# A change to a kernel

A Trainium2 kernel in raw Bass. Each change is traced through the code before it is run; then its result is given, and at the end why.

## The inputs

From the reference program:

~~~python
D_MODEL = 1024
BATCH = 1
SEQ = 512
DEPTH = 1
DEC_BATCH = 8
DEC_SEQ = 4
PAST_LEN = 2048
PAGE_SIZE = 128
HEAD_DIM = 64
N_MLSTM_HEADS = 8
N_NSA_HEADS = 8
N_KV_HEADS = 2
GQ = N_NSA_HEADS // N_KV_HEADS
MLSTM_W = N_MLSTM_HEADS * HEAD_DIM
NSA_W = N_NSA_HEADS * HEAD_DIM
MIX_WIDTH = MLSTM_W + NSA_W
KV_W = N_KV_HEADS * HEAD_DIM
MLSTM_CHUNK = 64
MLSTM_CONV = 4
CMP_BLOCK = 32
SEL_BLOCK = 64
SEL_TOPK = 16
WINDOW = 512
NSA_QBLOCK = 64
N_BUCKETS = 32
MAX_DISTANCE = 128
D_FF = 2688
FFN_CONV = 3
ALPHA = (2.0 * DEPTH) ** 0.25
BETA = (8.0 * DEPTH) ** -0.25
LN_EPS = 1e-5
IN_SIZES = (2 * MLSTM_W, MLSTM_W, MLSTM_W, N_MLSTM_HEADS, N_MLSTM_HEADS,
            NSA_W, KV_W, KV_W, KV_W, KV_W, KV_W, KV_W, 3 * N_NSA_HEADS)
IN_WIDTH = sum(IN_SIZES)
kernel_name = "hymba_mlstm_nsa_convffn_decode_step"
~~~

The reference program's inputs, by name, type and shape:

~~~text
x_prompt: float32 [1, 512, 1024]
x_sample: float32 [8, 4, 1024]
cache_nsa_kv: float32 [160, 128, 4, 2, 64]
cache_win_kv: float32 [8, 512, 2, 2, 64]
state_mlstm_c: float32 [8, 8, 64, 64]
state_mlstm_n: float32 [8, 8, 64]
state_mlstm_m: float32 [8, 8]
state_mlstm_conv: float32 [8, 3, 1024]
state_ffn_conv: float32 [8, 2, 5376]
page_table: int32 [8, 16]
w_in: float32 [1024, 3368]
b_in: float32 [3368]
mlstm_conv_w: float32 [4, 1024]
mlstm_conv_b: float32 [1024]
mlstm_norm_w: float32 [512]
nsa_pool_w: float32 [2, 32, 2]
rel_bias: float32 [32, 8]
w_out: float32 [1024, 1024]
ln1_w: float32 [1024]
ln1_b: float32 [1024]
w_up: float32 [1024, 5376]
b_up: float32 [5376]
ffn_conv_w: float32 [3, 5376]
ffn_conv_b: float32 [5376]
w_down: float32 [2688, 1024]
b_down: float32 [1024]
ln2_w: float32 [1024]
ln2_b: float32 [1024]
~~~

## The kernel

This version passes the check below. Parts that the changes do not touch are left out, as marked.

~~~python
import math
from contextlib import ExitStack
import numpy as np
import concourse.bass as bass
from concourse import mybir
F32 = mybir.dt.float32
F32R = mybir.dt.float32r
I32 = mybir.dt.int32
ALU = mybir.AluOpType
ACT = mybir.ActivationFunctionType
AX = mybir.AxisListType.X
D = 1024
KD = D // 128
T = 512
QT = T // 128
NB, TS = 8, 4
SG, GROUPS = 4, 2
ROWS = 32
NS = NB * TS
NT = T + NS
HALF = T // 2
H, HD = 8, 64
NG, GQ = 2, 4
ZT = 27
UP = 42
FT = UP // 2
# ... lines 27 to 31 left out
QUADS = PAGES // 4
SETS = 1 + QUADS
V_RING = 4
# ... lines 35 to 41 stand in the diff
WIN = 512
ALPHA = 2.0 ** 0.25
# ... lines 44 to 48 left out
Z_G, Z_NQ = 0, 1
Z_SK, Z_WK, Z_SV, Z_WV, Z_CK, Z_CV = 5, 6, 7, 8, 9, 10
Z_MQ, Z_MK, Z_MO, Z_MV = 11, 15, 19, 23
G_I, G_F, G_N = 0, 32, 64
def table(*widths):
    at, n = {}, 0
    for name, w in widths:
        at[name] = (n, w)
        n += w
# ... lines 58 to 64 stand in the diff
                  ("rowsel", 256))
NREL = 640
# ... lines 67 to 161 left out
def layer(nc, a):
    with ExitStack() as ctx:
        def sb(name, shape, dt=F32):
            return ctx.enter_context(nc.sbuf_tensor(name, shape, dt))
        def sem(name):
# ... lines 167 to 173 stand in the diff
                ("mixt", [128, KD, NT]),
                ("arena", [128, 11296]))]
        with ExitStack() as scope:
# ... lines 177 to 182 stand in the diff
        smem = sb("smem", [128, 2 * SCW])
        gfx = sb("gfx", [64, NT])
        gf = gfx[0:8, :]
        dsc = sb("dsc", [128, 1256])
# ... lines 187 to 195 left out
        s4 = sb("s4", [128, 32])
        var = sb("var", [128, 32])
        epsc = sb("epsc", [128, 1])
        sm = sb("sm", [128, 72])
        wpad = sb("wpad", [128, NG * (4 + 80 + 2 * CW)])
# ... lines 201 to 206 stand in the diff
            n, w = C128[name]
            return cst[:, n:n + w]
# ... lines 209 to 211 left out
        def vec(name, i, p0=0, p1=128):
            n = COL[name][0] + i
            return col[p0:p1, n:n + 1]
# ... lines 215 to 217 left out
        ident, causal, avg, ones = k128("ident"), k128("causal"), k128("avg"), k128("ones")
# ... lines 219 to 225 left out
        hm = dsc[:, 0:192].rearrange("p (n c) -> p n c", n=8)
        mc = dsc[:, 192:408].rearrange("p (n c) -> p n c", n=8)
# ... lines 228 to 234 stand in the diff
        rows = mixt[0:40, 0:4, :].rearrange("p k c -> p (k c)")[:, 0:2048].rearrange("p (s c) -> p s c", s=2)
# ... lines 236 to 239 left out
        def by_block(ap):
            return ap.rearrange("p (n c) -> p n c", c=128)
# ... lines 242 to 263 left out
        kcp = work[:, 3840:3856]
        mxs = work[:, 3856:3872].rearrange("p (n g) -> p n g", g=NG)
        den = work[:, 3872:3896]
        cmx = work[:, 3896:3904]
# ... lines 268 to 282 stand in the diff
        pages = arena[:, 8224:11296].rearrange("p (s c) -> p s c", s=PAGE_RING)
        vkey = arena[:, 8224:11296].rearrange("p (k s c) -> p k s c", k=6, s=SG)
        score = smem[:, :].rearrange("p (g c) -> p g c", g=GROUPS)
        pts = [k128("onehot")[:, 0:512], k128("maskw")]
# ... lines 287 to 299 left out
        st = sm[:, 40:56]
        gr = sm[:, 56:64]
        def wide(t, n=KD):
# ... lines 303 to 320 stand in the diff
        conv_done, silu_done = sem("conv_done"), sem("silu_done")
# ... lines 322 to 324 left out
        rel_sb, rel_out, tb_in = sem("rel_sb"), sem("rel_out"), sem("tb_in")
# ... lines 326 to 339 left out
        np_pv = sem("np_pv")
# ... lines 341 to 360 stand in the diff
        pg_used, nd_z, nd_qb, nd_pp, nd_pe = (sem(n) for n in ("pg_used", "nd_z", "nd_qb", "nd_pp", "nd_pe"))
# ... lines 362 to 375 left out
        def by_sequence(buf, n, width):
            at = buf.shape[2] - NB * width
            return buf[:, n % buf.shape[1], at:at + NB * width].rearrange("p (b t) -> p b t", b=NB)
        def bc(ap, n):
            return ap.unsqueeze(len(ap.shape)).broadcast_to(list(ap.shape) + [n])
# ... lines 381 to 383 left out
        I_OUT, I_UP, I_DOWN = ZT, ZT + KD, ZT + KD + UP
        def high(eng, out, src):
            return eng.activation(out, src, ACT.Copy)
        def low(eng, out, src, hi):
            return eng.tensor_tensor(out, src, hi.bitcast(F32), ALU.subtract)
# ... lines 389 to 452 left out
        def stream(eng, kind, part, issued, g, i, h):
            if h == 0 and g < GROUPS:
                done = ring_item(g, i, 1 if i < 0 else 3) + 1
# ... lines 456 to 475 left out
        def _(sp):
            def load_weights(i):
# ... lines 478 to 480 left out
                sp.dma_start(wring[:, i % RING, 0:width], w[n]).then_inc(w_land[i % RING], 16)
            for k in range(KD // 2):
                sp.dma_start(xt[:, 2 * k:2 * k + 2, :], a["xt"][:, 2 * k:2 * k + 2, :]).then_inc(xin[k], 16)
# ... lines 484 to 491 left out
            sp.wait_ge(consts, NCONST)
            for n in range(ZT):
# ... lines 494 to 497 left out
                if n == Z_CV + 2:
                    sp.wait_ge(z_dve, Z_CV)
                    sp.dma_start(a["out_zkv"], zt[:, Z_SK:Z_SK + 6, :]).then_inc(stored, 16)
                if n == Z_MO + 1:
                    sp.wait_ge(conv_done, 8)
# ... lines 503 to 508 stand in the diff
            sp.dma_start(ctv, a["ct"]).then_inc(sd_in, 16)
            sp.dma_start(ntv, a["nt"]).then_inc(sd_in, 16)
            sp.wait_ge(w_used, ZT)
            sp.dma_start(n0, a["n0"]).then_inc(sd_in, 16)
            for i in range(I_OUT, I_OUT + RING):
                load_weights(i)
            sp.wait_ge(ml_ce, QT)
            sp.dma_start(a["out_c_p"], carried[:, QT % 2]).then_inc(st_cp, 16)
            sp.wait_ge(sd_dve, 4)
            sp.dma_start(a["out_m_s"], s32[:, 24:32]).then_inc(stored, 16)
            sp.wait_ge(sd_cn, 4)
            sp.dma_start(a["out_c_s"], ctv).then_inc(st_cs, 16)
            sp.wait_ge(sd_end, 1)
            sp.dma_start(a["out_n_s"], n0).then_inc(st_n, 16)
            sp.wait_ge(sd_end, 2)
            sp.wait_ge(st_cs, 16)
            sp.wait_ge(stored, 64)
            sp.dma_start(a["out_win_s"], a["win"][:, TS:, :]).then_inc(stored, 16)
            sp.dma_start(hf, a["hf"]).then_inc(hist, 16)
            sp.wait_ge(np_mx, QT)
            for k in range(KD):
# ... lines 530 to 539 stand in the diff
                sp.wait_ge(s, 16)
        @block.gpsimd
        def _(pool):
# ... lines 543 to 590 left out
            for t in range(4):
                c3 = ctv[:, t, :].rearrange("p (b e) -> p b e", b=NB)
                pool.tensor_tensor(c3, c3, bc(scb[:, 8 * t:8 * t + 8], HD), ALU.mult).then_inc(sd_cm, 1)
            pool.wait_ge(st_cp, 16)
            pool.memset(scp, 0.0).then_inc(np_z, 1)
# ... lines 596 to 617 stand in the diff
                step(act, "act", ins)
            def constant(dst, name):
                act.dma_start(dst if name in ("ohp", "hm", "m0") else dst[tuple(slice(None) for _ in dst.shape)],
# ... lines 621 to 626 left out
            for k in range(KD):
                act.wait_ge(xin[k // 2], 16)
                high(act, arena_hi[:, k, :], xt[:, k, :]).then_inc(x_hi, 1)
# ... lines 630 to 633 left out
            def silu(n):
# ... lines 635 to 637 left out
                act.activation(zt[:, Z_MQ + n, T:NT].rearrange("p (b t) -> p b t", b=NB),
                               by_sequence(tq, n, 7)[:, :, 0:TS], ACT.Silu).then_inc(silu_done, 1)
            def conv_rows(m):
# ... lines 641 to 646 left out
                us = u[:, 515:571].rearrange("p (b t) -> p b t", b=NB)
# ... lines 648 to 652 left out
            def sigmoid_rows(n):
                if n == Z_G:
                    dst, src, b = gsig[:, :], q4[n % 2][G_N:G_N + 24], vec("b_in", n, G_N, G_N + 24)
                else:
                    dst, src, b = zt[:, n, :], q4[n % 2], vec("b_in", n)
# ... lines 658 to 683 left out
            def cmp_keys_t(p):
                t = bundle("cmp_keys", p)
                for g in range(NG):
                    q = slice(64 * g, 64 * g + 64)
                    for s in range(SG):
                        last = act.activation(kct[q, s].rearrange("p (u k c) -> p u k c", u=QUADS, k=4),
# ... lines 690 to 746 left out
            for n in range(ZT):
# ... lines 748 to 762 left out
                if n == Z_G:
                    act.wait_ge(g_pre, 1)
                    link(act.activation(lnb[:, :], gf, ACT.Abs))
                    link(act.activation(lnb[:, :], lnb[:, :], ACT.Exp, scale=-1.0))
# ... lines 767 to 774 stand in the diff
                for _, half in steps[2:]:
                    decode_half(*half)
            for i in range(QT + 1):
                n = 128 if i < QT else NS
                act.wait_ge(tok_t, 3 * i + 2)
                act.activation(tk[0:n, i, :], bank[5][0:n, :], ACT.Copy, scale=QS).then_inc(tok_k_ev, 1)
                act.wait_ge(tok_t, 3 * i + 3)
                act.activation(tkv[0:n, i, :, :].rearrange("p k c -> p (k c)"), bank[7][0:n, :],
                               ACT.Copy).then_inc(tok_k_ev, 1)
# ... lines 784 to 787 left out
            act.activation(var[:, :], var[:, :], ACT.Sqrt, bias=epsc[:, :], scale=1.0 / HD).then_inc(ml_sd, 1)
# ... lines 789 to 793 left out
            act.activation(at_sb, bank[4][0:32, 0:256], ACT.Copy).then_inc(sd_at, 1)
# ... lines 795 to 814 left out
            def probs_t(m):
# ... lines 816 to 818 left out
                for g in range(NG):
                    act.wait_ge(np_t, NG * m + g + 1)
                    act.activation(ptb[:, m % 2, g, 0:w], bank[4 + g][:, 0:w], ACT.Copy).then_inc(np_te, 1)
# ... lines 822 to 839 left out
            act.wait_ge(np_mx, QT)
# ... lines 841 to 847 stand in the diff
                act.wait_ge(ln_d, shifted_rows(base // KD, m))
                if m >= 2:
                    act.wait_ge(ln_a, (KD - 1) * (base // KD) + m - 1)
# ... lines 851 to 888 stand in the diff
                act.wait_ge(f_conv, 2 * i + 1)
                t = tf[:, 2 * i % 4, 0:560]
                act.activation(t, t, ACT.Gelu_apprx_tanh).then_inc(f_gelu, 1)
            def gated_hi(i):
                act.wait_ge(f_done, i + 1)
# ... lines 894 to 919 stand in the diff
                        gated_hi(n // 2 - 1)
            gated_hi(FT - 1)
            for m in range(KD):
                if m == 1:
                    shifted(1)
                    squared(KD, 0)
                for c in range(DOWN_PARTS):
                    i = I_DOWN + DOWN_PARTS * m + c
                    if i + 2 < len(ITEMS):
# ... lines 929 to 940 stand in the diff
                step(dve, "dve", ins)
            split_lo(dve, 0)
            for k in range(KD):
                dve.wait_ge(x_hi, k + 1)
                low(dve, xt_lo[:, k, :], xt[:, k, :], arena_hi[:, k, :]).then_inc(x_lo, 1)
# ... lines 946 to 969 left out
            def gates_in():
                dve.wait_ge(w_used, Z_G + 1)
                dve.wait_ge(gl_set, 2)
                for dst, p in ((gi, G_I), (gf, G_F)):
                    src, b = q4[Z_G % 2][p:p + 8], vec("b_in", Z_G, p, p + 8)
                    dve.tensor_scalar(dst[:, 0:T].rearrange("p (c t) -> p c t", c=2), src[:, :, 0:HALF], b, None, ALU.add)
                    last = dve.tensor_scalar(dst[:, T:NT], src[:, 1, HALF:HALF + NS], b, None, ALU.add)
# ... lines 977 to 1016 left out
            def sample_queries():
                dve.wait_ge(nd_z, 1)
                dve.wait_ge(z_dve, 4)
                for g in range(NG):
                    p = slice(64 * g, 64 * g + 64)
                    last = dve.tensor_copy(qb[p, :, 16 * g:16 * g + 16].rearrange("p b (j q) -> p b j q", j=GQ),
# ... lines 1023 to 1102 left out
            def to_mix(p):
                dve.wait_ge(nd_o, 2 * p + 2)
                for h in range(NG):
                    q = slice(64 * h, 64 * h + 64)
                    last = dve.tensor_copy(mixd[q, p].rearrange("p j (s q) -> p s j q", s=SG),
# ... lines 1108 to 1330 left out
            for t in range(4):
                last = dve.scalar_tensor_tensor(out=mixt[:, t, T:NT], in0=bank[4][:, 32 * t:32 * t + 32],
# ... lines 1333 to 1404 left out
            for k in range(KD):
                dve.wait_ge(m_hi, k + 1)
                low(dve, mixt_lo[:, k, :], mixt[:, k, :], arena_hi[:, k, :]).then_inc(m_lo, 1)
            def residual(base, m):
                t = xt[:, m, :]
                if base == 0:
                    if m == 0:
                        dve.wait_ge(xin2, 16 * KD)
# ... lines 1413 to 1420 stand in the diff
                dve.wait_ge(w_used, I_OUT + m + 1 if base == 0 else I_DOWN + DOWN_PARTS * (m + 1))
                t = xt[:, m, :]
                t2, p = t[:, 0:T].rearrange("p (c t) -> p c t", c=2), q4[m % 2]
                if base == 0 and m == 0:
                    dve.scalar_tensor_tensor(out=t2, in0=t2, scalar=ALPHA, in1=p[:, :, 0:HALF], op0=ALU.mult, op1=ALU.add)
                    dve.scalar_tensor_tensor(out=t[:, T:NT], in0=t[:, T:NT], scalar=ALPHA, in1=p[:, 1, HALF:HALF + NS],
                                             op0=ALU.mult, op1=ALU.add).then_inc(ln_d, 1)
                else:
# ... lines 1429 to 1470 stand in the diff
                residual(0, m)
                added(0, m)
# ... lines 1473 to 1480 stand in the diff
            def gate(i):
                dve.wait_ge(f_gelu, i + 1)
                dve.wait_ge(f_conv, 2 * i + 2)
                t1, t2 = tf[:, 2 * i % 4, :], tf[:, (2 * i + 1) % 4, :]
                s1, s2 = (by_sequence(tf, n, 6)[:, :, 0:TS] for n in (2 * i, 2 * i + 1))
                dve.tensor_tensor(zt[:, i, 0:T], t1[:, 0:T], t2[:, 0:T], ALU.mult)
# ... lines 1487 to 1526 stand in the diff
                    gate(n // 2 - 1)
                    if n >= 4:
                        gated_lo(n // 2 - 2)
# ... lines 1530 to 1538 stand in the diff
                    if i + 2 < len(ITEMS):
                        split_lo(dve, i + 2)
                added(KD, m)
# ... lines 1542 to 1556 stand in the diff
                for c in range(parts):
                    i = first + c
                    pe.wait_ge(w_lo, i + 1)
                    for k in range(kt):
                        kk = c * kt + k
                        if split is not None:
                            pe.wait_ge(split, kk + 1)
                        wh = whi[:, i % 2, 128 * k:128 * k + 128]
                        wl = wring_r[:, i % RING, 128 * k:128 * k + 128]
                        end = kk == parts * kt - 1
                        for n, (w, x) in enumerate(((wh, hi(kk)), (wh, lo(kk)), (wl, hi(kk)))):
                            pe.matmul(out[:, 0, 0:HALF], w, x[:, 0:HALF], start=(kk == 0 and n == 0),
                                      stop=(end and n == 2))
                            mm = pe.matmul(out[:, 1, 0:width - HALF], w, x[:, HALF:width],
                                           start=(kk == 0 and n == 0), stop=(end and n == 2))
                        if k == kt - 1:
                            mm.then_inc(w_used, 1)
                        for at, what, args in between:
                            if at == kk:
                                what(*args)
            def by_k(t):
                return lambda k: t[:, k, :]
# ... lines 1579 to 1592 left out
            def copied(*name):
# ... lines 1594 to 1957 left out
            def output(i, h, v, probs, start=False, stop=False):
                p, j = slice(64 * (h // 4), 64 * (h // 4) + 64), h % 4
                return pe.matmul(bank[6][p, 128 * j:128 * j + 128], v, probs, start=start, stop=stop,
                                 skip_group_check=True)
# ... lines 1962 to 2012 left out
                        cmp_transposed(i + 1)
# ... lines 2014 to 2026 stand in the diff
                if m >= 3:
                    pe.wait_ge(ln_d, shifted_rows(0, m - 2))
                project(q4[m % 2], I_OUT + m, 1, by_k(arena_hi), by_k(mixt_lo), KD, m_lo if m == 0 else None,
                        [(3, first_mean, (0,))] if m == 1 else ())
            def down_tile(m):
                if m == 2:
                    pe.wait_ge(ln_d, unshifted(1))
                elif m >= 3:
                    pe.wait_ge(ln_d, shifted_rows(1, m - 2))
                else:
                    pe.wait_ge(f_u, UP - 1 + m)
# ... lines 2038 to 2042 left out
            for n in range(UP):
# ... lines 2044 to 2064 stand in the diff
    qk, v, o, i, f, nq = start[0:6]
    gates = [-1] * 128
# ... lines 2067 to 2138 left out
def kernel(**inputs):
# ... lines 2140 to 2158 left out
    fc = o["fconv"].transpose(1, 0, 2).reshape(-1, 18)[inv]
# ... lines 2160 to 2167 left out
~~~

## The check

Each version is built for the chip and then run in the instruction-level simulator with its race detector on. The run must end, and the outputs must be finite and agree with the reference within bounds. A version can fail by a data race, a semaphore race, a deadlock, NaN or inf, wrong values, a read of memory that it has not written, or a refusal by the build. The simulator fills memory that was never written with NaN and refuses most reads of bytes that still belong to an earlier tile. The race detector takes semaphore waits and drains, with what follows from them, as order. Queue order serves between TensorE's matmuls and transposes, except in the row-tile case below; on another engine it does not order a compute instruction's write after an earlier compute instruction's read, whatever the distance. It also counts as data races, when nothing orders them, two engines on one PSUM bank and 32-partition quadrant, reads included; two matmuls from different row tiles of one tiling mode into one bank and quadrant; and two Pool instructions in which different Q7 cores both read or both write the same 16 partitions, the cores being counted from each operand's start partition. A wait on an engine's compute instruction covers its earlier compute instructions. Most reads of SBUF or PSUM bytes last written under another tensor's name are refused, padding included.

## Change 1, to the kernel above

~~~diff
--- before.py
+++ after.py
@@ -35,7 +35,6 @@
 FIRST, TAIL = 5, 21
 CW = 44
 PAIRS, LAG = QT * 2 * GQ, 2
-RAW, POOLED = 5, 6
 SCW = PAST + NB * TS
 POOL_PAGES = 160
 NBLK, TOPK = 32, 16
@@ -58,7 +57,6 @@
     return at, n
 COL, NCOL = table(("b_in", ZT), ("mconv_w", 32), ("mconv_b", 8), ("norm_w", 4), ("ln1_w", 8), ("ln1_b", 8),
                   ("b_up", UP), ("fconv_w", 3 * UP), ("fconv_b", UP), ("b_down", 8), ("ln2_w", 8), ("ln2_b", 8))
-LAST_ORDER = (0, 6, 1, 2, 7, 3, 4, 5)
 C128, NC128 = table(("ident", 128), ("causal", 128), ("avg", 128), ("ones", 128), ("hblk", 8), ("onehot", 580),
                       ("maskw", 512), ("maskn", 64), ("jsum", 128), ("headmask", 8), ("kvmask", 2))
 C32, NC32 = table(("trib", 32), ("selend", 32), ("selb", 8), ("bm", 8), ("maskb", 32),
@@ -167,7 +165,7 @@
             return ctx.enter_context(nc.semaphore(name))
         def large(suffix, dt):
             return [(name + suffix, shape, dt) for name, shape in (
-                ("xt", [128, KD, NT]),
+                ("xt", [128, KD, NT + 2]),
                 ("zt", [128, ZT, NT]),
                 ("wring", [128, RING, 1024]),
                 ("whi", [128, 2, 1024]),
@@ -177,6 +175,8 @@
             xt_r, zt_r, wring_r, whi, mixt_r, arena_r = (
                 scope.enter_context(nc.sbuf_tensor(*t)) for t in large("_r", F32R))
         xt, zt, wring, whi_f, mixt, arena = (sb(*t) for t in large("", F32))
+        raw_lo, work = xt_r, xt[:, :, :].rearrange("p k c -> p (k c)")
+        xt_r, xt = (t[:, :, 0:NT] for t in (xt_r, xt))
         cst = sb("cst", [128, NC128])
         c32 = sb("c32", [32, NC32])
         col = sb("col", [128, NCOL])
@@ -201,6 +201,7 @@
         relp = sb("relp", [128, 136])
         ptab = sb("ptab", [1, 128], I32)
         relrow = nc.dram_tensor("relrow", (H, 128, NREL), F32, kind="Internal")
+        relone = nc.dram_tensor("relone", (H, NREL), F32, kind="Internal")
         q4 = [ctx.enter_context(nc.psum_tensor(f"q{i}", [128, 2, 512], F32)) for i in range(4)]
         bank = [q4[i // 2][:, i % 2, :] for i in range(8)]
         def k128(name):
@@ -228,7 +229,6 @@
         ohp = smem[0:32, 2700:2700 + 2 * NREL]
         ctv = smem[:, 0:2048].rearrange("p (c n) -> p c n", c=4)
         vexp = smem[0:32, 2048:4096].rearrange("p (s c) -> p s c", s=4)
-        work = xt[:, :, :].rearrange("p k c -> p (k c)")
         comb = work[:, 0:520].rearrange("p (q t e) -> p q t e", q=2, t=4)
         sq = work[:, 520:1032].rearrange("p (h d) -> p h d", h=H)
         carried = work[:, 1040:1560].rearrange("p (s t e) -> p s t e", s=2, t=4)
@@ -268,15 +268,16 @@
         gsc = work[:, 3904:3912]
         dens = den[:, 8:].rearrange("p (n g) -> p n g", g=NG)
         shift, total, squares, sq_m = (smem[:, NT * n:NT * n + NT] for n in range(4))
-        mean, rstd = arena[:, 6000:6000 + NT], arena[:, 6600:6600 + NT]
-        scaled = [arena[:, 7200 + 600 * n:7200 + 600 * n + NT] for n in range(2)]
+        mean, rstd = dsc[:, 0:NT], dsc[:, NT:2 * NT]
+        spare = cst[:, C128["onehot"][0]:]
+        scaled = [spare[:, 600 * n:600 * n + NT] for n in range(2)]
         tf = smem[:, 0:2248].rearrange("p (s c) -> p s c", s=4)
         hf = smem[:, 2248:2248 + 672].rearrange("p (n c) -> p n c", n=UP)
         fc = smem[:, 2920:2920 + 756].rearrange("p (n c) -> p n c", n=UP)
         uf = zt[:, 21:27, :].rearrange("p k c -> p (k c)")[:, 0:2248].rearrange("p (s c) -> p s c", s=4)
         s32 = whi_f[0:32, 1, 864:1024]
         sc8 = sb("sc8", [8, 8])
-        rowsum = sb("rowsum", [128, 2, 2])
+        rowsum, tok5 = sm[:, 40:42], sm[:, 44:49]
         sw, biasw, ptw = arena[:, 4352:4896], arena[:, 4896:5408], arena[:, 5408:5920]
         qb = arena[:, 5920:6176].rearrange("p (b m) -> p b m", b=NB)
         vring = arena[:, 6176:8224].rearrange("p (k s c) -> p k s c", k=V_RING, s=SG)
@@ -303,18 +304,18 @@
             return t[:, 0:n * NT].rearrange("p (k c) -> p k c", k=n)
         xt_lo, mixt_lo, zt_lo = xt_r, mixt_r, zt_r
         arena_hi = wide(arena_r)
-        x1_hi = mixt_lo
-        f_hi_arena = wide(arena_r, FT - 1)
+        raw_hi = arena_r[:, 12 * NT:12 * NT + KD * (NT + 2)].rearrange("p (k c) -> p k c", k=KD)
+        f_hi_arena = wide(arena_r, 12)
         f_hi_last = zt_r[:, 21:27, :].rearrange("p k c -> p (k c)")[:, 2256:2256 + NT]
-        raw_hi, raw_lo = (zt_r[:, :, :].rearrange("p k c -> p (k c)")[:, n:n + KD * (NT + 2)]
-                          .rearrange("p (k c) -> p k c", k=KD) for n in (3 * NT, 3 * NT + KD * (NT + 2)))
         def f_hi_of(i):
-            return f_hi_arena[:, i, :] if i < FT - 1 else f_hi_last
+            if i < KD:
+                return mixt_r[:, i, :]
+            return f_hi_arena[:, i - KD, :] if i < FT - 1 else f_hi_last
         consts = sem("consts")
         xin = [sem(f"x_part{k}") for k in range(KD // 2)]
         w_hi, w_lo = sem("w_hi"), sem("w_lo")
         x_hi, x_lo, m_hi, m_lo = sem("x_hi"), sem("x_lo"), sem("m_hi"), sem("m_lo")
-        y_hi, y_lo, f_hi, f_lo = sem("y_hi"), sem("y_lo"), sem("f_hi"), sem("f_lo")
+        f_hi, f_lo = sem("f_hi"), sem("f_lo")
         w_land = [sem(f"w_land{i}") for i in range(RING)]
         w_used = sem("w_used")
         z_act, z_dve = sem("z_act"), sem("z_dve")
@@ -341,20 +342,21 @@
         st_cp, st_n, st_cs = sem("st_cp"), sem("st_n"), sem("st_cs")
         np_mx = sem("np_mx")
         xin2, hist = sem("xin2"), sem("hist")
-        ln_d, ln_q, ln_a, ln_y, ln_nd, ln_np = (sem(n) for n in ("ln_d", "ln_q", "ln_a", "ln_y", "ln_nd", "ln_np"))
+        ln_d, ln_q, ln_a, ln_y, ln_u = (sem(n) for n in ("ln_d", "ln_q", "ln_a", "ln_y", "ln_u"))
         ln_pe, ln_act, ln_dve = sem("ln_pe"), sem("ln_act"), sem("ln_dve")
         rw_hi, rw_lo, rw_u = sem("rw_hi"), sem("rw_lo"), sem("rw_u")
+        f_u, f_one, f_conv, f_gelu, f_done, f_last = (sem(n) for n in (
+            "f_u", "f_one", "f_conv", "f_gelu", "f_done", "f_last"))
         def unshifted(n):
             return (KD + 1) * n + 1
         def shifted_rows(n, m):
             return (KD + 1) * n + m + 2
-        MEANS = {"first": 1, "all": 2, "squares": 3}
-        STEPS = {"shift": 1, "mean2": 2, "mean": 3, "root": 4}
-        def summed(n, what):
-            return 3 * n + MEANS[what]
-        def stat(n, what):
-            return 4 * n + STEPS[what]
-        f_u, f_conv, f_gelu, f_done = (sem(n) for n in ("f_u", "f_conv", "f_gelu", "f_done"))
+        PE_STAT = {"first": 1, "mean": 2, "tokens": 3, "spread": 4}
+        ACT_STAT = {"shift": 1, "root": 2, "copied": 3}
+        def pe_stat(n, what):
+            return 4 * n + PE_STAT[what]
+        def act_stat(n, what):
+            return 3 * n + ACT_STAT[what]
         pg_land = [sem(f"pg_land{i}") for i in range(PAGE_RING)]
         v_land = [sem(f"v_land{i}") for i in range(V_RING)]
         wv_land = sem("wv_land")
@@ -503,6 +505,8 @@
                     sp.dma_start(a["out_mconv"], mc).then_inc(stored, 16)
                     sp.dma_start(a["out_m_p"], lnb[:, T - 1:T]).then_inc(stored, 16)
             sp.wait_ge(rel_out, 16)
+            sp.dma_start(relrow.ap(), relone.ap().unsqueeze(1).broadcast_to([H, 128, NREL])).then_inc(rel_out, 16)
+            sp.wait_ge(rel_out, 32)
             sp.wait_ge(nd_mx, GROUPS)
             shifted = bass.AP(tensor=relrow, offset=127, ap=[[NREL - 1, 128], [128 * NREL, H], [1, 512]])
             sp.dma_start(tb, shifted).then_inc(tb_in, 16)
@@ -530,10 +534,10 @@
                 sp.dma_start(xt[:, k, :], a["xt"][:, k, :]).then_inc(xin2, 16)
             for i in range(I_OUT + RING, len(ITEMS)):
                 load_weights(i)
-            sp.wait_ge(f_conv, UP)
+            sp.wait_ge(f_last, UP)
             sp.dma_start(a["out_fconv"], fc).then_inc(stored, 16)
-            for n, m in enumerate(LAST_ORDER):
-                sp.wait_ge(ln_y, KD + n + 1)
+            for m in range(KD):
+                sp.wait_ge(ln_y, m + 1)
                 sp.dma_start(a["out_y"][:, m, :], xt[:, m, :]).then_inc(stored, 16)
             sp.wait_ge(stored, 16 * (6 + KD))
             for s in (st_cp, st_n, st_cs):
@@ -596,22 +600,11 @@
             pool.wait_ge(np_mx, QT)
             pool.wait_ge(hist, 16)
             pool.memset(uf[:, :, 0:2], 0.0).then_inc(prep, 1)
-            def centred(m):
-                pool.tensor_tensor(xt[:, m, :], xt[:, m, :], mean, ALU.subtract).then_inc(ln_np, 1)
-            def unit(at, m):
-                pool.wait_ge(ln_np, at)
-                pool.tensor_tensor(xt[:, m, :], xt[:, m, :], rstd, ALU.mult).then_inc(ln_np, 1)
-            pool.wait_ge(ln_act, stat(0, "mean"))
-            pool.wait_ge(ln_dve, 2)
-            for m in range(POOLED):
-                centred(m)
-                unit(2 * m + 1, m)
-            pool.wait_ge(ln_act, stat(1, "mean"))
-            for m in range(POOLED, KD):
-                centred(m)
-            pool.wait_ge(ln_dve, 4)
-            for m in range(POOLED, KD):
-                unit(POOLED + m + 1, m)
+            for n in range(UP):
+                pool.wait_ge(f_u, n + 1)
+                pool.tensor_copy(fc[:, n, 0:2], uf[:, n % 4, 512:514])
+                pool.tensor_copy(fc[:, n, 2:18].rearrange("p (b t) -> p b t", b=NB),
+                                 by_sequence(uf, n, 6)[:, :, 4:6]).then_inc(f_last, 1)
         @block.scalar
         def _(act):
             def link(ins):
@@ -767,8 +760,7 @@
                     act.activation(lnb[:, :], lnb[:, :], ACT.Ln, bias=1.0).then_inc(g_ln, 1)
                 if n == 4:
                     act.wait_ge(rel_sb, 1)
-                    act.dma_start(relrow.ap(), ohp[0:8, NREL:2 * NREL].unsqueeze(1).broadcast_to([8, 128, NREL])) \
-                        .then_inc(rel_out, 16)
+                    act.dma_start(relone.ap(), ohp[0:8, NREL:2 * NREL]).then_inc(rel_out, 16)
                     act.wait_ge(g_col, 1)
                     act.activation(emp[:, 0:32], gcol[:, 32:64], ACT.Exp, scale=-1.0)
                     act.activation(emp[:, 64:160], emp[:, 64:160], ACT.Exp).then_inc(g_em, 1)
@@ -841,7 +833,7 @@
             for k in range(KD):
                 high(act, arena_hi[:, k, :], mixt[:, k, :]).then_inc(m_hi, 1)
             def shifted(n):
-                act.wait_ge(ln_pe, summed(n, "first"))
+                act.wait_ge(ln_pe, pe_stat(n, "first"))
                 act.activation(shift[:, 0:T].rearrange("p (c t) -> p c t", c=2), q4[2][:, :, 0:HALF], ACT.Copy, scale=float(KD))
                 act.activation(shift[:, T:NT], q4[2][:, 1, HALF:HALF + NS], ACT.Copy, scale=float(KD)).then_inc(ln_act, 1)
             def squared(base, m):
@@ -851,38 +843,20 @@
                 act.activation(squares if m == 0 else sq_m, xt[:, m, :], ACT.Square).then_inc(ln_q, 1)
             def raw_high(m):
                 act.activation(raw_hi[:, m, 0:NT], xt[:, m, :], ACT.Identity, scale=vec("ln1_w", m)).then_inc(rw_hi, 1)
-            def statistics(n):
-                act.wait_ge(ln_pe, summed(n, "all"))
-                act.activation(shift[:, 0:T].rearrange("p (c t) -> p c t", c=2), q4[2][:, :, 0:HALF], ACT.Square)
-                act.activation(shift[:, T:NT], q4[2][:, 1, HALF:HALF + NS], ACT.Square).then_inc(ln_act, 1)
-                act.activation(mean[:, 0:T].rearrange("p (c t) -> p c t", c=2), q4[2][:, :, 0:HALF], ACT.Copy)
-                act.activation(mean[:, T:NT], q4[2][:, 1, HALF:HALF + NS], ACT.Copy).then_inc(ln_act, 1)
+            def root(n):
                 act.wait_ge(ln_dve, 2 * n + 1)
-                act.activation(rstd, rstd, ACT.Sqrt, bias=epsc[:, :]).then_inc(ln_act, 1)
-            def affine(n, w, b, m, done, at):
-                act.wait_ge(done, at)
-                act.activation(xt[:, m, :], xt[:, m, :], ACT.Identity, bias=vec(b, m), scale=vec(w, m)).then_inc(ln_y, 1)
-            def affine_high(m):
-                affine(m, "ln1_w", "ln1_b", m, *((ln_np, 2 * m + 2) if m < POOLED else (ln_nd, m - POOLED + 1)))
-                act.wait_ge(ln_y, m + 1)
-                high(act, x1_hi[:, m, :], xt[:, m, :]).then_inc(y_hi, 1)
+                act.activation(tok5[:, :], tok5[:, :], ACT.Sqrt, bias=epsc[:, :]).then_inc(ln_act, 1)
             for m in range(KD):
                 if m == 1:
                     shifted(0)
                     squared(0, 0)
-                    ones_w, ones_b = (col[:, COL[name][0]:COL[name][0] + KD] for name in ("ln1_w", "ln1_b"))
-                    high(act, raw_hi[:, :, NT], ones_w)
-                    high(act, raw_hi[:, :, NT + 1], ones_b).then_inc(rw_hi, 1)
                     raw_high(0)
+                    high(act, raw_hi[:, :, NT], col[:, COL["ln1_w"][0]:COL["ln1_w"][0] + KD])
+                    high(act, raw_hi[:, :, NT + 1], col[:, COL["ln1_b"][0]:COL["ln1_b"][0] + KD]).then_inc(rw_hi, 1)
                 split_hi(act, I_OUT + m + 2)
                 if m >= 1:
-                    if m == KD - 1:
-                        act.wait_ge(ln_d, shifted_rows(0, m))
-                        raw_high(m)
-                        squared(0, m)
-                    else:
-                        squared(0, m)
-                        raw_high(m)
+                    squared(0, m)
+                    raw_high(m)
             act.wait_ge(hist, 16)
             act.wait_ge(prep, 4)
             def gelu(i):
@@ -894,26 +868,31 @@
                 high(act, f_hi_of(i), zt[:, i, :]).then_inc(f_hi, 1)
             for n in range(UP):
                 if n == 0:
-                    statistics(0)
+                    root(0)
                 split_hi(act, I_UP + n + 2)
+                act.activation(rowsum[:, n % 2:n % 2 + 1], q4[n % 2][:, 1, HALF + NS + 1:HALF + NS + 2], ACT.Identity,
+                               bias=vec("b_up", n))
+                if n == 0:
+                    act.wait_ge(ln_pe, pe_stat(0, "mean"))
+                    act.activation(mean[:, 0:T].rearrange("p (c t) -> p c t", c=2), q4[2][:, :, 0:HALF], ACT.Copy)
+                    act.activation(mean[:, T:NT], q4[2][:, 1, HALF:HALF + NS], ACT.Copy)
+                    act.wait_ge(ln_pe, pe_stat(0, "spread"))
+                    act.activation(rstd[:, 0:T], bank[6], ACT.Copy)
+                    act.activation(rstd[:, T:NT], bank[7][:, 0:NS], ACT.Copy).then_inc(ln_act, 1)
                 if n >= 4:
                     act.wait_ge(f_conv, n - 3)
-                u = uf[:, n % 4, :]
+                    act.wait_ge(f_last, n - 3)
+                    act.wait_ge(f_done, (n - 4) // 2 + 1)
+                u, b, t = uf[:, n % 4, :], rowsum[:, n % 2:n % 2 + 1], scaled[n % 2]
                 us = by_sequence(uf, n, 6)
-                act.activation(us[:, :, 0:2], hf[:, n, :].rearrange("p (b t) -> p b t", b=NB), ACT.Copy)
-                if n < RAW:
-                    act.wait_ge(rw_u, n + 1)
-                    b, t = rowsum[:, n % 2, 1:2], scaled[n % 2]
-                    act.activation(u[:, 2:514], t[:, 0:T], ACT.Identity, bias=b)
-                    act.activation(us[:, :, 2:6], t[:, T:NT].rearrange("p (b t) -> p b t", b=NB), ACT.Identity,
-                                   bias=b).then_inc(f_u, 1)
-                else:
-                    act.activation(u[:, 2:514].rearrange("p (c t) -> p c t", c=2), q4[n % 2][:, :, 0:HALF],
-                                   ACT.Identity, bias=vec("b_up", n))
-                    act.activation(us[:, :, 2:6], q4[n % 2][:, 1, HALF:HALF + NS].rearrange("p (b t) -> p b t", b=NB),
-                                   ACT.Identity, bias=vec("b_up", n)).then_inc(f_u, 1)
-                for m in {1: (0, 1), 2: (2, 3), 3: (4, 5, 6, 7)}.get(n, ()):
-                    affine_high(m)
+                link(act.activation(us[:, :, 0:2], hf[:, n, :].rearrange("p (b t) -> p b t", b=NB), ACT.Copy))
+                act.wait_ge(rw_u, n + 1)
+                act.activation(u[:, 2:514], t[:, 0:T], ACT.Identity, bias=b, scale=-1.0)
+                act.activation(us[:, :, 2:6], t[:, T:NT].rearrange("p (b t) -> p b t", b=NB), ACT.Identity,
+                               bias=b, scale=-1.0).then_inc(f_u, 1)
+                act.wait_ge(f_u, n + 1)
+                act.activation(tf[:, n % 4, 0:560], u[:, 0:560], ACT.Identity, bias=vec("fconv_b", n),
+                               scale=vec("fconv_w", n)).then_inc(f_one, 1)
                 if n % 2 == 1:
                     gelu(n // 2)
                     if n >= 3:
@@ -929,12 +908,12 @@
                         split_hi(act, i + 2)
                 if m >= 1:
                     squared(KD, m)
-            statistics(1)
-            for n, m in enumerate(LAST_ORDER):
-                if m < POOLED:
-                    affine(n, "ln2_w", "ln2_b", m, ln_nd, KD - POOLED + m + 1)
-                else:
-                    affine(n, "ln2_w", "ln2_b", m, ln_np, 2 * POOLED + m - POOLED + 3)
+            act.activation(s4[:, 0:1], epsc[:, :], ACT.Sqrt)
+            root(1)
+            for m in range(KD):
+                act.wait_ge(ln_u, m + 1)
+                act.activation(xt[:, m, :], xt[:, m, :], ACT.Identity, bias=vec("ln2_b", m),
+                               scale=vec("ln2_w", m)).then_inc(ln_y, 1)
         @block.vector
         def _(dve):
             def link(ins):
@@ -1413,8 +1392,11 @@
                     else:
                         link(dve.scalar_tensor_tensor(out=t, in0=t, scalar=ALPHA, in1=shift, op0=ALU.mult, op1=ALU.subtract))
                 else:
-                    link(dve.tensor_tensor(t, xt_lo[:, m, :].bitcast(F32), x1_hi[:, m, :].bitcast(F32), ALU.add))
-                    link(dve.tensor_scalar(t, t, ALPHA, vec("b_down", m), ALU.mult, ALU.add))
+                    link(dve.tensor_tensor(t, raw_lo[:, m, 0:NT].bitcast(F32), raw_hi[:, m, 0:NT].bitcast(F32), ALU.add))
+                    link(dve.tensor_tensor(t, t, rstd, ALU.mult))
+                    link(dve.scalar_tensor_tensor(out=t, in0=mean, scalar=vec("ln1_w", m), in1=t, op0=ALU.mult,
+                                                  op1=ALU.subtract))
+                    link(dve.tensor_scalar(t, t, -ALPHA, var[:, m:m + 1], ALU.mult, ALU.add))
                     if m >= 1:
                         link(dve.tensor_tensor(t, t, shift, ALU.subtract))
             def added(base, m):
@@ -1429,42 +1411,40 @@
                     dve.tensor_tensor(t2, t2, p[:, :, 0:HALF], ALU.add)
                     dve.tensor_tensor(t[:, T:NT], t[:, T:NT], p[:, 1, HALF:HALF + NS], ALU.add).then_inc(ln_d, 1)
             def first_shifted(base):
-                dve.wait_ge(ln_act, stat(base // KD, "shift"))
+                dve.wait_ge(ln_act, act_stat(base // KD, "shift"))
                 dve.wait_ge(ln_d, unshifted(base // KD))
                 dve.tensor_tensor(xt[:, 0, :], xt[:, 0, :], shift, ALU.subtract).then_inc(ln_d, 1)
+                dve.wait_ge(ln_d, shifted_rows(base // KD, 0))
             def sums(base, m):
                 dve.wait_ge(ln_d, shifted_rows(base // KD, m))
-                link(dve.tensor_tensor(total, xt[:, 0, :] if m == 1 else total, xt[:, m, :], ALU.add))
+                link(dve.tensor_tensor(total, total, xt[:, m, :], ALU.add))
             def sums_of_squares(base, m):
                 dve.wait_ge(ln_q, base + m + 1)
                 dve.tensor_tensor(squares, squares, sq_m, ALU.add).then_inc(ln_a, 1)
                 dve.wait_ge(ln_a, (KD - 1) * (base // KD) + m)
             def raw_low(m):
-                dve.wait_ge(rw_hi, m + 2)
+                dve.wait_ge(rw_hi, m + 1 if m == 0 else m + 2)
                 dve.scalar_tensor_tensor(out=raw_lo[:, m, 0:NT], in0=xt[:, m, :], scalar=vec("ln1_w", m),
                                          in1=raw_hi[:, m, 0:NT].bitcast(F32), op0=ALU.mult,
                                          op1=ALU.subtract).then_inc(rw_lo, 1)
             def variance(n):
-                dve.wait_ge(ln_act, stat(n, "mean2"))
-                dve.wait_ge(ln_pe, summed(n, "squares"))
-                dve.tensor_tensor(rstd[:, 0:T].rearrange("p (c t) -> p c t", c=2), q4[3][:, :, 0:HALF],
-                                  shift[:, 0:T].rearrange("p (c t) -> p c t", c=2), ALU.subtract)
-                dve.tensor_tensor(rstd[:, T:NT], q4[3][:, 1, HALF:HALF + NS], shift[:, T:NT], ALU.subtract).then_inc(ln_dve, 1)
+                dve.wait_ge(ln_pe, pe_stat(n, "tokens"))
+                link(dve.tensor_copy(var[:, 8:13], bank[6][:, 0:5]))
+                link(dve.tensor_tensor(var[:, 8:13], var[:, 8:13], var[:, 8:13], ALU.mult))
+                dve.tensor_tensor(tok5[:, :], bank[7][:, 0:5], var[:, 8:13], ALU.subtract).then_inc(ln_dve, 1)
             def inverse(n):
-                dve.wait_ge(ln_act, stat(n, "root"))
-                dve.reciprocal(rstd, rstd).then_inc(ln_dve, 1)
-                dve.wait_ge(ln_dve, 2 * n + 2)
-            def centred(m):
-                return dve.tensor_tensor(xt[:, m, :], xt[:, m, :], mean, ALU.subtract)
-            def unit(m):
-                dve.tensor_tensor(xt[:, m, :], xt[:, m, :], rstd, ALU.mult).then_inc(ln_nd, 1)
-            def normalised_low(m):
-                dve.wait_ge(y_hi, m + 1)
-                low(dve, xt_lo[:, m, :], xt[:, m, :], x1_hi[:, m, :]).then_inc(y_lo, 1)
+                dve.wait_ge(ln_act, act_stat(n, "root"))
+                link(dve.reciprocal(tok5[:, :], tok5[:, :]))
+                dg = scaled[0]
+                dve.tensor_tensor(by_block(dg[:, 0:T]), ident.unsqueeze(1).broadcast_to([128, 4, 128]),
+                                  bc(tok5[:, 0:4], 128), ALU.mult)
+                dve.tensor_tensor(dg[:, T:NT], ident[:, 128 - NS:128], tok5[:, 4:5].broadcast_to([128, NS]),
+                                  ALU.mult).then_inc(ln_dve, 1)
             for m in range(KD):
                 if m == 1:
                     first_shifted(0)
-                    dve.wait_ge(rw_hi, 1)
+                    link(dve.tensor_copy(total, xt[:, 0, :]))
+                    dve.wait_ge(rw_hi, 2)
                     for c, name in ((NT, "ln1_w"), (NT + 1, "ln1_b")):
                         low(dve, raw_lo[:, :, c], col[:, COL[name][0]:COL[name][0] + KD], raw_hi[:, :, c])
                     raw_low(0)
@@ -1473,8 +1453,8 @@
                 split_lo(dve, I_OUT + m + 2)
                 if m >= 1:
                     sums(0, m)
+                    sums_of_squares(0, m)
                     raw_low(m)
-                    sums_of_squares(0, m)
             def gated_lo(i):
                 dve.wait_ge(f_hi, i + 1)
                 low(dve, zt_lo[:, i, :], zt[:, i, :], f_hi_of(i)).then_inc(f_lo, 1)
@@ -1487,40 +1467,29 @@
                 dve.tensor_tensor(zt[:, i, T:NT].rearrange("p (b t) -> p b t", b=NB), s1, s2,
                                   ALU.mult).then_inc(f_done, 1)
             def scaled_rows(n):
-                p, r, t = q4[n % 2], rowsum[:, n % 2, :], scaled[n % 2]
+                p, t = q4[n % 2], scaled[n % 2]
                 dve.wait_ge(w_used, I_UP + n + 1)
+                if n == 0:
+                    dve.wait_ge(ln_act, act_stat(0, "copied"))
                 if n >= 2:
                     dve.wait_ge(f_u, n - 1)
-                dve.tensor_scalar(r[:, 0:1], p[:, 1, HALF + NS:HALF + NS + 1], -1.0, None, ALU.mult)
-                link(dve.tensor_scalar(r[:, 1:2], p[:, 1, HALF + NS + 1:HALF + NS + 2], vec("b_up", n), None, ALU.add))
+                c1 = p[:, 1, HALF + NS:HALF + NS + 1]
                 dve.scalar_tensor_tensor(out=t[:, 0:T].rearrange("p (c t) -> p c t", c=2),
-                                         in0=mean[:, 0:T].rearrange("p (c t) -> p c t", c=2), scalar=r[:, 0:1],
-                                         in1=p[:, :, 0:HALF], op0=ALU.mult, op1=ALU.add)
-                link(dve.scalar_tensor_tensor(out=t[:, T:NT], in0=mean[:, T:NT], scalar=r[:, 0:1],
-                                              in1=p[:, 1, HALF:HALF + NS], op0=ALU.mult, op1=ALU.add))
+                                         in0=mean[:, 0:T].rearrange("p (c t) -> p c t", c=2), scalar=c1,
+                                         in1=p[:, :, 0:HALF], op0=ALU.mult, op1=ALU.subtract)
+                link(dve.scalar_tensor_tensor(out=t[:, T:NT], in0=mean[:, T:NT], scalar=c1,
+                                              in1=p[:, 1, HALF:HALF + NS], op0=ALU.mult, op1=ALU.subtract))
                 dve.tensor_tensor(t, t, rstd, ALU.mult).then_inc(rw_u, 1)
             for n in range(UP):
                 if n == 0:
                     variance(0)
                     inverse(0)
-                    dve.wait_ge(ln_act, stat(0, "mean"))
-                for m in {4: (6, 7)}.get(n, ()):
-                    normalised_low(m)
                 split_lo(dve, I_UP + n + 2)
-                if n < RAW:
-                    scaled_rows(n)
-                for m in {0: (6,), 1: (7,)}.get(n, ()):
-                    link(centred(m))
-                    unit(m)
-                for m in {2: (0, 1), 3: (2, 3, 4, 5)}.get(n, ()):
-                    normalised_low(m)
-                dve.wait_ge(f_u, n + 1)
+                scaled_rows(n)
+                dve.wait_ge(f_one, n + 1)
                 u, t = uf[:, n % 4, :], tf[:, n % 4, 0:560]
-                link(dve.tensor_scalar(t, u[:, 0:560], vec("fconv_w", n), vec("fconv_b", n), ALU.mult, ALU.add))
                 link(dve.scalar_tensor_tensor(out=t, in0=u[:, 1:561], scalar=vec("fconv_w", UP + n),
                                               in1=t, op0=ALU.mult, op1=ALU.add))
-                dve.tensor_copy(fc[:, n, 0:2], u[:, 512:514])
-                dve.tensor_copy(fc[:, n, 2:18].rearrange("p (b t) -> p b t", b=NB), by_sequence(uf, n, 6)[:, :, 4:6])
                 dve.scalar_tensor_tensor(out=t, in0=u[:, 2:562], scalar=vec("fconv_w", 2 * UP + n),
                                          in1=t, op0=ALU.mult, op1=ALU.add).then_inc(f_conv, 1)
                 if n % 2 == 0 and n >= 2:
@@ -1530,9 +1499,13 @@
             gate(FT - 1)
             gated_lo(FT - 2)
             gated_lo(FT - 1)
+            dve.tensor_scalar(var[:, 0:8], col[:, COL["ln1_b"][0]:COL["ln1_b"][0] + KD], ALPHA, None, ALU.mult)
+            link(dve.tensor_tensor(mean, mean, rstd, ALU.mult))
+            link(dve.tensor_tensor(var[:, 0:8], var[:, 0:8], col[:, COL["b_down"][0]:COL["b_down"][0] + KD], ALU.add))
             for m in range(KD):
                 if m == 1:
                     first_shifted(KD)
+                    link(dve.tensor_copy(total, xt[:, 0, :]))
                 residual(KD, m)
                 for c in range(DOWN_PARTS):
                     i = I_DOWN + DOWN_PARTS * m + c
@@ -1542,15 +1515,21 @@
                 if 1 <= m < KD - 1:
                     sums(KD, m)
                     sums_of_squares(KD, m)
-            dve.wait_ge(ln_act, stat(1, "mean"))
-            for m in (0, 1):
-                link(centred(m))
+            def centred(m):
+                dve.tensor_tensor(xt[:, m, 0:T].rearrange("p (c t) -> p c t", c=2),
+                                  xt[:, m, 0:T].rearrange("p (c t) -> p c t", c=2), q4[2][:, :, 0:HALF], ALU.subtract)
+                link(dve.tensor_tensor(xt[:, m, T:NT], xt[:, m, T:NT], q4[2][:, 1, HALF:HALF + NS], ALU.subtract))
+            dve.wait_ge(ln_pe, pe_stat(1, "mean"))
+            centred(0)
             variance(1)
-            for m in range(2, POOLED):
-                link(centred(m))
+            centred(1)
             inverse(1)
-            for m in range(POOLED):
-                unit(m)
+            for m in range(2, KD):
+                centred(m)
+            dve.wait_ge(ln_pe, pe_stat(1, "spread"))
+            for m in range(KD):
+                dve.tensor_tensor(xt[:, m, 0:T], xt[:, m, 0:T], bank[6], ALU.mult)
+                dve.tensor_tensor(xt[:, m, T:NT], xt[:, m, T:NT], bank[7][:, 0:NS], ALU.mult).then_inc(ln_u, 1)
         @block.tensor
         def _(pe):
             def project(out, first, parts, hi, lo, kt, split=None, between=(), width=NT):
@@ -2014,13 +1993,23 @@
             def average(src, out, first=True, last=True):
                 pe.matmul(out[:, 0, 0:HALF], avg, src[:, 0:HALF], start=first, stop=last)
                 return pe.matmul(out[:, 1, 0:HALF + NS], avg, src[:, HALF:NT], start=first, stop=last)
+            def token_means(src, out, first=True, last=True):
+                for j, t in enumerate((0, 128, 256, 384, NT - 128)):
+                    mm = pe.matmul(out[:, j:j + 1], src[:, t:t + 128], avg[:, 0:1], start=(first and j == 0), stop=last,
+                                   skip_group_check=True)
+                return mm
             def first_mean(n):
                 pe.wait_ge(ln_d, unshifted(n))
                 average(xt[:, 0, :], q4[2]).then_inc(ln_pe, 1)
             def means():
                 pe.wait_ge(ln_a, KD - 1)
+                token_means(total, bank[6])
                 average(total, q4[2]).then_inc(ln_pe, 1)
-                average(squares, q4[3]).then_inc(ln_pe, 1)
+                token_means(squares, bank[7]).then_inc(ln_pe, 1)
+            def spread(n):
+                pe.wait_ge(ln_dve, 2 * n + 2)
+                pe.matmul(bank[6], ones, scaled[0][:, 0:T], start=True, stop=True)
+                pe.matmul(bank[7][:, 0:NS], ones, scaled[0][:, T:NT], start=True, stop=True).then_inc(ln_pe, 1)
             def out_tile(m):
                 if m == 2:
                     pe.wait_ge(ln_d, unshifted(0))
@@ -2044,21 +2033,21 @@
                 if n < 2:
                     pe.wait_ge(ln_d, shifted_rows(0, KD - 2 + n))
                 else:
-                    pe.wait_ge(rw_u if n - 2 < RAW else f_u, n - 1)
-                if n < RAW:
-                    project(q4[n % 2], I_UP + n, 1, by_k(raw_hi), by_k(raw_lo), KD, rw_lo if n == 0 else None,
-                            [(5, means, ())] if n == 0 else (), NT + 2)
-                else:
-                    project(q4[n % 2], I_UP + n, 1, by_k(x1_hi), by_k(xt_lo), KD, y_lo if n == RAW else None)
+                    pe.wait_ge(f_u, n - 1)
+                project(q4[n % 2], I_UP + n, 1, by_k(raw_hi), by_k(raw_lo), KD, rw_lo if n == 0 else None,
+                        {0: [(4, means, ())], 1: [(2, spread, (0,))]}.get(n, ()), NT + 2)
             for m in range(KD):
                 down_tile(m)
             pe.wait_ge(ln_a, 2 * KD - 3)
             average(total, q4[2], last=False)
+            token_means(total, bank[6], last=False)
+            token_means(squares, bank[7], last=False)
             pe.wait_ge(ln_d, shifted_rows(1, KD - 1))
             average(xt[:, KD - 1, :], q4[2], first=False).then_inc(ln_pe, 1)
-            average(squares, q4[3], last=False)
+            token_means(xt[:, KD - 1, :], bank[6], first=False)
             pe.wait_ge(ln_q, 2 * KD)
-            average(sq_m, q4[3], first=False).then_inc(ln_pe, 1)
+            token_means(sq_m, bank[7], first=False).then_inc(ln_pe, 1)
+            spread(1)
 def feature_columns():
     groups = [2 * 512, 512, 512, 8, 8, 512] + [128] * 6 + [24]
     start = np.cumsum([0] + groups)
~~~

### Trace

1. The hunks, in order.
- Constants: `RAW`, `POOLED` and `LAST_ORDER` go.
- `xt` rows grow from 544 to 546 columns. `raw_lo` becomes the whole `xt_r`, and `work` the whole of `xt`.
- New DRAM `relone`. `mean`/`rstd` move to `dsc`, `scaled` to `cst`, and `rowsum`/`tok5` to `sm`.
- `raw_hi` moves to `arena_r`. `f_hi_of` is split over `mixt_r`, `arena_r` and `zt_r`.
- Semaphores: `y_*`, `ln_nd` and `ln_np` go; `ln_u`, `f_one` and `f_last` arrive; the statistics are renumbered.
- SP: broadcasts `relone` to `relrow`, waits `f_last`, and stores y in plain order.
- Pool: copies `fc` in place of the centring work.
- ACT: `root`, `rowsum` from PSUM, `f_one`, and the last affine on `ln_u`.
- DVE: token statistics on banks 6 and 7, a diagonal in `scaled[0]`, and `scaled_rows` for all 42 tiles.
- PE: `token_means`, `spread`, and raw projections of width 546.

2. Space and indices. `NT` = 512+32 = 544. `raw_hi` starts at 12*544 = 6528 and takes 8*546 = 4368, ending at 10896, below 11296. `f_hi_arena` holds 12 slots, for i = 8..19, and i = 20 takes `f_hi_last`. `dsc` needs 1088 of 1256. `scaled[1]` ends 1144 past the start of onehot; onehot+maskw+maskn is 580+512+64 = 1156, so `jsum` is untouched. `rowsum` at 40:42 and `tok5` at 44:49 are disjoint within `sm`. These close.

3. The `_r` tensors are allocated in `scope`, and the F32 ones follow it. If they share bytes, does `raw_low` destroy xt rows too early? For m = 1..7 ACT issues `squared(0, m)` and then `raw_high(m)`. DVE runs `sums`, then `sums_of_squares` (waiting `ln_q` m+1), then `raw_low(m)` (waiting `rw_hi` m+2). `raw_high(0)` gives `rw_hi` 1, the two extra columns give 2, and row m gives m+2. For m = 0, `total` is copied with a link first, and `rw_hi` 2 covers `squared(0,0)`. Every reader of row m is finished before the overwrite. Later reads use the name `raw_lo`, until `residual(KD, m)` writes xt again. This closes.

4. Counts. `ln_pe`: first_mean 1, average 2, token_means 3, spread 4; the second norm gives 5..8, as `pe_stat` states. `ln_act`: shift 1, root 2, copied 3, then 4 and 5. `ln_dve`: 1 and 2, then 3 and 4. `ln_a`: 7 after the first norm and 7+6 = 13 after the second, matching `KD - 1` and `2 * KD - 3`. These close.

5. Could tile 0 of the up projection deadlock? ACT at n=0 waits for spread, which PE issues inside projection 1 at kk = 2. That needs `ln_dve` 2, from `inverse(0)`, which needs `root(0)`, issued by ACT before that wait. ACT also issues `split_hi(I_UP+2)` before it, so DVE's split can proceed. There is no cycle.

6. Banks 6 and 7. `token_means` starts only at j=0. By the Trainium skill's PSUM page, that start clears the bank's written-bits, and the other columns then overwrite. DVE reads after tokens, and `spread` overwrites after `ln_dve` 2n+2. ACT copies after `spread`. The diagonal's last 32 columns use `ident[:, 96:128]` with tok5 column 4, which covers tokens 416..543, so p = 96+c is token 512+c. The overwrite of `scaled[0]` in `scaled_rows(0)` waits for `copied`, which follows the PE read. These close.

7. Tiles n of the up loop: who touches `q4[n % 2]`? PE writes it and increments `w_used` to I_UP+n+1. ACT now reads `q4[n % 2][:, 1, HALF + NS + 1:HALF + NS + 2]` into `rowsum`, straight after `split_hi(act, I_UP + n + 2)`. DVE in `scaled_rows(n)` reads `c1 = p[:, 1, HALF + NS:...]` and `p[:, 1, 0:HALF]` of the same bank, on all 128 partitions. Is there an order between the two engines?

8. Trip n=0: DVE waits `ln_act` 3 (copied). ACT issues that increment after `rowsum(0)`, so the DVE read follows the ACT read. Ordered.

9. Trip n=1, bank 3. ACT order is `split_hi(I_UP+3)`, the `rowsum` read, link, `rw_u` 2. DVE order is `split_lo(I_UP+3)`, wait `w_used` I_UP+2, then the reads; the `n == 0` and `n >= 2` waits do not apply. `split_lo`'s body is left out. A wait it makes on `split_hi` would cover only ACT work before `rowsum(1)`. `rowsum(1)` raises no semaphore of its own. The next ACT increment after it is the linked copy, whose semaphore no printed DVE line waits on, and then `f_u` 2, which comes only after `rw_u` 2. In the other direction, ACT's wait on `rw_u` 2 stands after the `rowsum` read. Neither read is ordered after the other.

10. Trip n=20: DVE waits `f_u` 19, which is ACT's tile 18. ACT has waited `rw_u` 20, which is tile 19. Neither covers tile 20 in bank 1. At n=41 it is the same, in bank 3. The pattern repeats on 41 tiles.

11. Does a pair of reads matter? The Trainium skill's PSUM page says that two different engines on one bank and quadrant collide, reads against reads included, even on disjoint columns. The check counts it as a data race. In the previous version DVE alone read the bank for n < RAW and ACT alone afterwards, so this pairing is new.

12. The remaining places. Pool's `fc` copies wait `f_u` n+1, and ACT reuses `uf` only after `f_last` n-3. `tf` reuse waits `f_done`. `rowsum` reuse follows a same-engine wait on `f_u`. SP's second `rel_out` increment comes after the wait for 16. In the tail, `centred` reads banks 4 and 5 while PE writes 6 and 7. No further fault shows.

13. Weighing: space, counts, aliasing and progress hold. The unordered ACT and DVE reads of one PSUM bank, first at n=1 in bank 3, follow from printed lines and hold on every schedule. The forecast is a data race reported between the `rowsum` activation and `scaled_rows`.

Verdict before the run: it fails with a data race (chance of passing: 6 in 100).

### Result

The version failed with a data race.

~~~text
PsumBankConflict: PSUM bank conflict (core 0): DVE READ(q1) and the earlier Activation READ(q1) both use PSUM bank 3, partitions 0-31, and nothing orders them: the earlier instruction is Activation instruction #398 and engine DVE is only synchronized with Activation instructions through #397.
Prior Instruction I-5427 : ACT Activation out=[dt.float32@sm_set+41:[[72, 128], [1, 1]]] in=[dt.float32@q1_set+801:[[1024, 128], [1, 1]], dt.float32@col_set+88:[[321, 128], [1, 1]], 1, 0] func=ActivationFunctionType.Identity 
Current Instruction I-7466 : DVE TensorScalarPtr wait:S[w_used]>=37 out=[dt.float32@cst_set+1120:[[1814, 128], [1, 512]]] in=[dt.float32@dsc_set:[[1256, 128], [1, 512]], dt.float32@q1_set+800:[[1024, 128], [1, 1]], dt.float32@q1_set:[[1024, 128], [512, 2], [1, 256]]] op0=AluOpType.mult reverse0=False op1=AluOpType.subtract reverse1=False apply_transpose=False is_tensor_scalar_addr=False is_scalar_tensor_tensor=True is_tensor_tensor_scan=False negate_second_output=False 
  Fi
~~~

## Trying a fix

Step 9 found this fault: `sm`+41 and `q1`+801 are `rowsum` at n=1, and `w_used` 37 with `cst`+1120 is `scaled_rows(1)`, in bank 3. A completion count on each `rowsum` read, awaited by DVE, orders all 42 tiles. The message is cut at "Fi".

~~~diff
--- before.py
+++ after.py
@@ -317,4 +317,5 @@
         x_hi, x_lo, m_hi, m_lo = sem("x_hi"), sem("x_lo"), sem("m_hi"), sem("m_lo")
         f_hi, f_lo = sem("f_hi"), sem("f_lo")
+        f_row = sem("f_row")
         w_land = [sem(f"w_land{i}") for i in range(RING)]
         w_used = sem("w_used")
@@ -872,5 +873,5 @@
                 split_hi(act, I_UP + n + 2)
                 act.activation(rowsum[:, n % 2:n % 2 + 1], q4[n % 2][:, 1, HALF + NS + 1:HALF + NS + 2], ACT.Identity,
-                               bias=vec("b_up", n))
+                               bias=vec("b_up", n)).then_inc(f_row, 1)
                 if n == 0:
                     act.wait_ge(ln_pe, pe_stat(0, "mean"))
@@ -1474,4 +1475,5 @@
                 if n >= 2:
                     dve.wait_ge(f_u, n - 1)
+                dve.wait_ge(f_row, n + 1)
                 c1 = p[:, 1, HALF + NS:HALF + NS + 1]
                 dve.scalar_tensor_tensor(out=t[:, 0:T].rearrange("p (c t) -> p c t", c=2),
~~~

Each `rowsum` read raises `f_row`, and DVE waits for n+1 before reading that bank; ACT's later `rw_u` wait orders the next reuse. No cycle appears: before `rowsum(n)`, ACT needs only DVE work that stands before `scaled_rows(n)`. One semaphore is added where the change removed more than it added. The remaining risk is a second fault behind the first, chiefly in aliased storage or the tail, whose left-out users cannot be checked; none shows in the printed lines. Chance of passing: 83 in 100.

The patched version passed the check.

The run confirms that the wait for `f_row` n+1 orders the two reads and that the rest of the change passes the check; the patched version was not run on a chip. The patch cures the fault and keeps the `rowsum` read on ACT. It gives up any overlap of that read with DVE's reads of the same tile, which the bank does not allow anyway. At n=0 the new wait is redundant beside `copied`. The printed lines show no other place to mend.

## Why change 1 failed

The stated check decides the case: two engines on one PSUM bank and quadrant need an order, reads included. In the earlier passing kernel, DVE alone read a tile's result for n < RAW and ACT alone later, so no tile's result was read by two engines.

A run on the chip can go wrong when the reads coincide: the PSUM page of the Trainium skill measured ScalarE-read against VectorE-read collisions, with an error and wrong data.

The trace in hindsight. Step 9 decided the case, and step 8 rightly cleared n=0. Step 9 left two things open because bodies are not printed: what `split_lo` waits for, and what `link` increments through `step`. The message settles both for this pair, since DVE's knowledge of ACT stops one instruction short of the read. The printed message reports only the pair at n=1; the patch orders step 10's later tiles by the same count.

Step 3's shared bytes and step 12's remaining places rest partly on left-out lines. So does the order of the `rowsum` read after the projection that writes the tile, since no printed ACT line waits for that projection. The patched version keeps them all, the `rowsum` reuse included, and its pass settles them for the simulator only.

To carry over. When an access to PSUM moves to another engine, check for each tile that it is ordered against every other engine's accesses to the same bank and quadrant, reads against reads included, even at different columns. An order found on the first trip may come from a wait that only that trip has.
